# A change to a kernel

A Trainium2 kernel in raw Bass. Each change is traced through the code before it is run; then its result is given, and at the end why.

## The inputs

From the reference program:

~~~python
D_MODEL = 1024
BATCH = 1
SEQ = 512
DEPTH = 1
DEC_BATCH = 8
DEC_SEQ = 4
PAST_LEN = 4096
PAGE_SIZE = 128
N_BRANCH = 4
BRANCH_W = D_MODEL // N_BRANCH
GDN_H = 4
GDN_DK = 64
GDN_DV = BRANCH_W // GDN_H
HG_H = 4
HG_DK = 64
HG_DV = BRANCH_W // HG_H
SSD_H = 8
SSD_P = BRANCH_W // SSD_H
SSD_N = 64
SSD_G = 2
ML_H = 4
ML_DK = 64
ML_DV = BRANCH_W // ML_H
CONV_K = 4
CHUNK = 64
D_FF = -(-8 * D_MODEL // (3 * 256)) * 256
EPS = 1e-6
NEG = -1e30
GDN_CONV_W = 2 * GDN_H * GDN_DK + GDN_H * GDN_DV
SSD_CONV_W = SSD_H * SSD_P + 2 * SSD_G * SSD_N
IN_SPLITS = (GDN_CONV_W, GDN_H * GDN_DV, GDN_H, GDN_H,
             HG_H * HG_DK, HG_H * HG_DK, HG_H * HG_DV, HG_H * HG_DV,
             SSD_H * SSD_P, SSD_CONV_W, SSD_H,
             ML_H * ML_DK, ML_H * ML_DK, ML_H * ML_DV, ML_H * ML_DV, ML_H, ML_H,
             N_BRANCH * D_MODEL)
kernel_name = 'hybrid_gdn_hgrn2_ssd_mlstm_step'
~~~

The reference program's inputs, by name, type and shape:

~~~text
x_prompt: float32 [1, 512, 1024]
x_sample: float32 [8, 4, 1024]
c_prompt: float32 [1, 1024]
c_sample: float32 [8, 1024]
state_gdn: float32 [1, 8, 4, 64, 64]
state_gdn_conv: float32 [1, 8, 3, 768]
state_hgrn: float32 [1, 8, 4, 64, 64]
state_ssd: float32 [1, 8, 8, 64, 32]
state_ssd_conv: float32 [1, 8, 3, 512]
state_mlstm_c: float32 [1, 8, 4, 64, 64]
state_mlstm_n: float32 [1, 8, 4, 64]
state_mlstm_m: float32 [1, 8, 4]
ada_w: float32 [1, 1024, 6144]
ada_b: float32 [1, 6144]
norm1_w: float32 [1, 1024]
norm2_w: float32 [1, 1024]
w_in: float32 [1, 1024, 7960]
gdn_conv_w: float32 [1, 4, 768]
gdn_conv_b: float32 [1, 768]
gdn_a_log: float32 [1, 4]
gdn_dt_bias: float32 [1, 4]
gdn_norm_w: float32 [1, 64]
hg_lb_logits: float32 [1, 256]
hg_norm_w: float32 [1, 64]
ssd_conv_w: float32 [1, 4, 512]
ssd_conv_b: float32 [1, 512]
ssd_a_log: float32 [1, 8]
ssd_dt_bias: float32 [1, 8]
ssd_d: float32 [1, 8]
ssd_norm_w: float32 [1, 256]
ml_b_i: float32 [1, 4]
ml_b_f: float32 [1, 4]
ml_norm_w: float32 [1, 64]
w_branch: float32 [1, 4, 256, 1024]
w_out: float32 [1, 1024, 1024]
ffn_w_in: float32 [1, 1024, 5632]
ffn_w_out: float32 [1, 2816, 1024]
final_norm_w: float32 [1024]
~~~

## The kernel

This version passes the check below. Parts that the changes do not touch are left out, as marked.

~~~python
from contextlib import ExitStack
import numpy as np
import concourse.bass as bass
from concourse import mybir
F32 = mybir.dt.float32
F32R = mybir.dt.float32r
U32 = mybir.dt.uint32
ALU = mybir.AluOpType
ACT = mybir.ActivationFunctionType
AX = mybir.AxisListType
P = 128
D = 1024
KD = D // P
T = 512
B0, C0, SCR = 5120, 8704, 11264
NB, ND = 8, 4
NS = NB * ND
TA = T + NS
HN = TA // 2
NT = T // P
FF = 2816
KF = FF // P
DK = 64
# ... lines 24 to 33 left out
GQ, GK, GV, GZ, HQ, HF, HI, HG, SZ, SX, SB, SC, MQ, MK, MV, MO = 0, 2, 4, 6, 8, 10, 12, 14, 16, 18, 20, 21, 22, 24, 26, 28
BR = [GV, GV + 1, HI, HI + 1, SX, SX + 1, MV, MV + 1]
CONV_G, CONV_S = [0, 1, 2, 3, 4, 5], [18, 19, 20, 21]
R_G, R_S, R_M, NR, R_I, R_B = 4, 32, 64, 96, 96, 100
T_G, T_S, T_M, NCOL = 0, 4, 12, 16
# ... lines 39 to 42 left out
Z_TILES = [2 * g + c for g in Z_ORDER for c in range(2)]
LAG = 8
PIECE = KF // 2 * P
M_GATE = len(Z_TILES)
M_WOUT = M_GATE + 4 * KD
M_FFA = M_WOUT + KD
# ... lines 49 to 74 left out
class Chain:
    def __init__(self, sem, stages):
        self.sem, self.stages = sem, stages
        self.at = {(t, name): n for n, (t, name, _) in enumerate(stages)}
# ... lines 79 to 82 left out
    def after(self, eng, t, name):
        eng.wait_ge(self.sem, self.at[(t, name)] + 1)
# ... lines 85 to 210 left out
    at = {c: 0 for c in chains}
# ... lines 212 to 298 left out
def trunk(nc, A, O):
    ctx = ExitStack()
    with ctx:
        ctx.enter_context(nc.allow_non_contiguous_dma(reason="state vectors, a few KB"))
        def sb(name, shape):
            return ctx.enter_context(nc.sbuf_tensor(name, shape, F32))
        def sem(name):
            return ctx.enter_context(nc.semaphore(name))
        ps = ctx.enter_context(nc.psum_tensor("ps", [P, 8, 512], F32))
# ... lines 308 to 321 left out
        MTr = sb("MTr", [P, TA])
        kg = sb("kg", [P, 2, TA])
        S_g = sb("S_g", [P, 2, DK])
        S_h = sb("S_h", [P, 2, DK])
        S_s = sb("S_s", [P, 4, 32])
        S_cn = sb("S_cn", [P, 2, 2, DK])
        S_c, S_n = S_cn[:, 0], S_cn[:, 1]
        Q_n = sb("Q_n", [P, 2, NB])
# ... lines 330 to 332 left out
        twice = [("ring", [P, R, SLOT]),
# ... lines 334 to 336 left out
                 ("high", [P, KD, TA])]
        guards = [nc.sbuf_tensor(name, shape, F32) for name, shape in twice]
        ring, hT, pj, scr, _ = (g.__enter__() for g in guards)
        for g in reversed(guards):
            g.__exit__(None, None, None)
        ring_parts, hT_parts, pj_parts, scr_parts, h_hi = (ctx.enter_context(nc.sbuf_tensor(name + "_parts", shape, F32R)) for name, shape in twice)
# ... lines 343 to 349 left out
        Q_s, Q_g, Q_h, Q_c = (pj[:, f:f + 2, :].rearrange("k a n -> k (a n)")[:, 0:1024].rearrange("k (p b v) -> k p b v", p=2, b=NB)
# ... lines 351 to 373 left out
        h_lo = hT_parts[:, :, :]
# ... lines 375 to 382 left out
        f_hi = [pj_parts[:, i, :] for i in range(8)] + [h_hi[:, i, :] for i in range(8)] + [h_lo[:, i, :] for i in range(KF - 16)]
# ... lines 384 to 388 left out
        def piece(m):
            if m < M_GATE:
                n, e = first["z"] + m // 2, m % 2
                return n, ring[:, n % R, :].rearrange("p (k c) -> p k c", k=KD)[:, :, e * P:(e + 1) * P]
            if m < M_WOUT:
                n, e = first["gate"] + (m - M_GATE) // 2, m % 2
                return n, ring[:, n % R, :].rearrange("p (k e c) -> p k e c", k=KD, e=2)[:, :, e, :]
            if m < M_FFA:
                n, e = first["wout"] + (m - M_WOUT) // 2, m % 2
                return n, ring[:, n % R, :].rearrange("p (k c) -> p k c", k=KD)[:, :, e * P:(e + 1) * P]
            if m < M_FFB:
                n, e = first["ffa"] + (m - M_FFA) // 2, m % 2
                return n, ring[:, n % R, :].rearrange("p (k e c) -> p k e c", k=KD, e=2)[:, :, e, :]
            n = first["ffb"] + m - M_FFB
            return n, ring[:, n % R, 0:PIECE].rearrange("p (k c) -> p k c", c=P)
        def parts(m):
            n = KD if m < M_FFB else KF // 2
            return (b[m % 2][:, 0:n * P].rearrange("p (k c) -> p k c", c=P) for b in (w_hi, w_lo))
# ... lines 407 to 416 left out
        d_q = {n: sem(f"d_q_{n}") for n in ("gdn", "hgrn", "ssd", "mlstm")}
# ... lines 418 to 420 left out
        w_split_hi, w_split = sem("w_split_hi"), sem("w_split")
        w_done = sem("w_done")
        gate_read = sem("gate_read")
        act_hi, act_split = sem("act_hi"), sem("act_split")
        normed = sem("normed")
        high_done = sem("high_done")
        z_ready = sem("z_ready")
        q_out = {n: sem(f"q_out_{n}") for n in ("ssd", "gdn", "hgrn", "mlstm")}
# ... lines 429 to 437 left out
        x_done, x_read = sem("x_done"), sem("x_read")
        tile_read = sem("tile_read")
        lin_done, lin_read = sem("lin_done"), sem("lin_read")
        stored = sem("stored")
        pre_s, gdn_s, hgrn_s, rest_s, mid_s = sem("pre"), sem("gdn"), sem("hgrn"), sem("rest"), sem("mid")
# ... lines 443 to 449 left out
        hgrn = Chain(hgrn_s, [s for t in (PRE, *PAIRS) for s in hgrn_stages(t)])
        rest = Chain(rest_s, [s for t in (PRE, *tiles) for s in ssd_stages(t)] + [s for t in tiles for s in mlstm_stages(t)])
        order = shared_order({"g": gdn.stages, "h": hgrn.stages, "s": rest.stages})
        mid = [("mod2", "dve")]
        for n in range(4):
            mid += [(f"o_sq{n}", "dve"), (f"o_ss{n}", "pe"), (f"o_rs{n}", "act")]
        mid += [("up", "pe"), ("upc", "dve"), ("ss2", "pe"), ("rs2", "act"), ("ffa", "pe"), ("ffac", "dve"), ("ss3", "pe"),
                ("rs3", "act"), ("cols3", "pe"), ("colc3", "dve")]
        mid = Chain(mid_s, [(0, n, e) for n, e in mid])
        phases = [("ada1", 8), ("window", len(MIX_ORDER) + 16), ("z", len(Z_ORDER)), ("gate", 16), ("wout", 4), ("ffa", 22), ("ffb", 16)]
# ... lines 460 to 476 left out
        tiles_before = {"wout": 0, "ffa": 8, "ffb": 30}
        def landed(eng, slot, n):
            if isinstance(n, int):
# ... lines 480 to 484 left out
        def _(sp):
# ... lines 486 to 492 left out
            def load(kind, slot, idx):
# ... lines 494 to 508 left out
                elif kind == "ffa":
# ... lines 510 to 540 left out
            for at, c0, w in ((R_G, C_GA, 4), (R_S, C_DT, 8), (R_M, C_MF, 4), (R_B, C_GB, 4), (R_I, C_MI, 4)):
                sp.dma_start(wsm[:, :, at:at + w], kp("w_in")[:, :, c0:c0 + w]).then_inc(d_wsm, 16)
            for at, name, c in ((R_G, "gdn_dt_bias", 0), (R_S, "ssd_dt_bias", 0), (R_M, "ml_b_f", 0),
                                (R_G, "gdn_a_log", 1), (R_S, "ssd_a_log", 1), (R_M, "ml_b_i", 2)):
# ... lines 545 to 548 left out
            for n in range(8, len(loads)):
# ... lines 550 to 556 left out
                if n == 11:
                    pre.after(sp, 0, "xc7")
                    sp.dma_start(x_out, part(0, KD * TA)).then_inc(d_xout, 16)
                    sp.dma_start(s_hist[0:3 * NB, :], A["state_ssd_conv"][0].rearrange("b k c -> (b k) c")).then_inc(d_hist, 16)
                    pre.after(sp, 0, "norm1")
                    sp.wait_ge(d_xout, 16)
                    sp.dma_start(g_hist[0:3 * NB, :], A["state_gdn_conv"][0].rearrange("b k c -> (b k) c")).then_inc(d_hist, 16)
                if n == 14:
                    for p in range(2):
                        for q in range(2):
                            at, h = slice(q * DK, (q + 1) * DK), 2 * p + q
                            for Qx, name, d in ((Q_g, "state_gdn", "gdn"), (Q_h, "state_hgrn", "hgrn")):
                                sp.dma_start(Qx[at, p], A[name][0, :, h].rearrange("b k v -> k b v")).then_inc(d_q[d], 16)
                            sp.dma_start(Q_n[at, p, :], A["state_mlstm_n"][0, :, h].rearrange("b k -> k b")).then_inc(d_q["mlstm"], 16)
# ... lines 571 to 573 left out
            rest.after(sp, NT, "s_statec")
            for p in range(2):
                for q in range(2):
                    sp.dma_start(Q_c[q * DK:(q + 1) * DK, p], A["state_mlstm_c"][0, :, 2 * p + q].rearrange("b k v -> k b v")).then_inc(d_q["mlstm"], 16)
            stored_at = [0]
            def store(dst, src):
                sp.dma_start(dst, src).then_inc(stored, 16)
                stored_at[0] += 16
            def heads(dst, S):
                for p in range(2):
                    for q in range(2):
                        store(dst[2 * p + q], S[q * DK:(q + 1) * DK, p])
            def qheads(dst, S, name):
                for p in range(2):
                    for q in range(2):
                        sp.dma_start(dst[:, 2 * p + q].rearrange("b k v -> k b v"), S[q * DK:(q + 1) * DK, p]).then_inc(q_out[name], 16)
            def lift_weights(d):
                if d >= 2:
                    sp.wait_ge(lin_done, 4 * (d - 1))
                sp.dma_start(wb_slot[d % 2], A["w_branch"][0].rearrange("n (k p) c -> p (n k) c", p=P)[:, :, d * P:(d + 1) * P]).then_inc(d_wb[d % 2], 16)
            for g in range(2):
# ... lines 595 to 624 stand in the diff
            for idx in range(R):
                sp.wait_ge(w_split, M_GATE + 2 * (counts["gate"] - R + idx) + 2)
                load("wout", slot_of("wout", idx), idx)
                if idx % 2 == 0:
                    lift_weights(6 + idx // 2)
            for idx in range(R):
                sp.wait_ge(w_split, M_WOUT + 2 * idx + 2)
                load("ffa", slot_of("ffa", idx), idx)
            with sp.Fori(0, 4) as i:
                for r in range(R):
                    sp.wait_ge(w_split, i * (2 * R) + (M_FFA + 2 * r + 2))
                    load("ffa", slot_of("ffa", r), i * R + (R + r))
            for idx in range(5 * R, counts["ffa"]):
                sp.wait_ge(w_split, M_FFA + 2 * (idx - R) + 2)
                load("ffa", slot_of("ffa", idx), idx)
            for idx in range(R):
                sp.wait_ge(w_split, M_FFB - 2 * (R - idx) + 2)
                load("ffb", slot_of("ffb", idx), (idx % 2, idx // 2))
            with sp.Fori(0, 3) as i:
                for r in range(R):
                    sp.wait_ge(w_split, i * R + (M_FFB + r + 1))
                    load("ffb", slot_of("ffb", r), (r % 2, i * 2 + (2 + r // 2)))
            for t in range(NT + 1):
# ... lines 648 to 650 left out
                store(O[0][0, t * P:(t + 1) * P, :] if t < NT else O[1].rearrange("b t d -> (b t) d"), yt)
            sp.wait_ge(stored, stored_at[0])
            for name, n in (("ssd", 8), ("gdn", 4), ("hgrn", 4), ("mlstm", 4)):
# ... lines 654 to 657 left out
        def _(pool):
# ... lines 659 to 663 left out
            for S in (S_g, S_h, S_s):
                pool.memset(S[:, :, :], 0.0)
            pool.memset(S_cn[:, :, :, :], 0.0)
            pool.drain().then_inc(zeroed, 1)
            for chain, name, tl, po, so, d in ((gdn, "g_tailc", g_tail, O[3], O[11], d_tail_g), (rest, "s_tailc", s_tail, O[6], O[14], d_tail_s)):
                chain.after(pool, PRE, name)
                pool.dma_start(po[0, 0], tl[NS - 3:NS, :]).then_inc(d, 16)
                for b in range(NB):
                    r0 = NS + ND * b + 1
                    pool.dma_start(so[0, b], tl[r0:r0 + 3, :]).then_inc(d, 16)
        @block.tensor
        def _(pe):
# ... lines 676 to 691 left out
            pre.after(pe, 0, "ctc")
            for d in range(KD):
# ... lines 694 to 700 left out
                for h in range(2):
                    last = mm(ps[:, 4 + h, 0:HN], ones, hT[:, d, h * HN:(h + 1) * HN], d == 0, d == KD - 1)
# ... lines 703 to 710 left out
            def sum_squares(d, n):
                pe.wait_ge(squared, n + d + 1)
                for h in range(2):
                    last = mm(ps[:, 4 + h, 0:HN], ones, pair_buf[d % 2][:, h * HN:(h + 1) * HN], d == 0, d == KD - 1)
                last.then_inc(summed, 1)
            def three(out, wh, wl, hi, lo, start, stop):
                mm(out, wh, hi, start, False)
                mm(out, wl, hi, False, False)
                return mm(out, wh, lo, False, stop)
            def unit_part(u, part_):
# ... lines 721 to 724 left out
                if kind == "mix":
# ... lines 726 to 728 left out
                    wh, (_, wl) = mix_hi(e), mix_weights(v, e)
                    for k in range(4 * e, 4 * e + 4):
                        if v == 0 and h == 0:
                            pe.wait_ge(h_split, k + 2)
                        c = slice(h * HN, (h + 1) * HN)
                        last = three(ps[:, bank, 0:HN], wh[:, k % 4, :], wl[:, k % 4, :], h_hi[:, k, c], h_lo[:, k, c], k == 0, k == KD - 1)
# ... lines 735 to 752 left out
            def half(q):
                return slice(q * DK, (q + 1) * DK)
            def block(t, j, b):
                return slice((t + j) * P + b * DK, (t + j) * P + (b + 1) * DK)
# ... lines 757 to 762 left out
            def q_products(bank, col, Qt, qs):
                for p in range(2):
                    for b in range(NB):
                        for q in range(2):
                            at = col + p * NS + ND * b
                            last = mm(ps[half(q), bank + q, at:at + ND], Qt[half(q), p, b, :], qs[half(q), p, ND * b:ND * b + ND],
                                      False, p == 1 and b == NB - 1)
                return last
            def gdn_pe():
# ... lines 772 to 776 left out
                for n in range(4):
                    gdn.begin(pe, PRE, f"g_l2_{n}")
                    for h in range(2):
                        last = mm(ps[:, 4 + h, 0:HN], b64, part(544 * n, TA)[:, h * HN:(h + 1) * HN])
# ... lines 781 to 783 left out
                for t in PAIRS[:-1]:
                    c = slice(t * P, (t + 2) * P)
# ... lines 786 to 790 left out
                    if t == 0:
                        rest.after(pe, PRE, "s_rcolc2")
                    for j in range(2):
                        for p in range(2):
                            at = slice(j * 256 + p * P, j * 256 + (p + 1) * P)
# ... lines 796 to 850 left out
                c = slice(T, TA)
# ... lines 852 to 922 left out
                outputs(t, 4, lambda h: g_u[0:w, h * DK:(h + 1) * DK], D_, S_g, Q_g, qs, 0).then_inc(gdn_s, 1)
# ... lines 924 to 1038 left out
            def hgrn_pe():
# ... lines 1040 to 1045 left out
                for t in PAIRS[:-1]:
# ... lines 1047 to 1080 left out
                    for n, S in enumerate((S_h, S_h1, S_h2, S_h3)):
                        j, b = n // 2, n % 2
                        for p in range(2):
                            for q in range(2):
                                col = j * P + p * DK
                                last = mm(ps[half(q), 6 + b, col:col + DK], S[half(q), p, :], f(hQ)[half(q), p, block(0, j, b)], False, j == 1 and p == 1)
# ... lines 1087 to 1089 left out
                c = slice(T, TA)
# ... lines 1091 to 1106 left out
                outputs(t, 6, lambda h: hV[0:w, h * DK:(h + 1) * DK], hD[0:w, 0:4 * w].rearrange("m (h l) -> m h l", h=4),
                        S_h, Q_h, f(hQ), 0).then_inc(hgrn_s, 1)
# ... lines 1109 to 1112 left out
            def rest_pe():
                rest.begin(pe, PRE, "s_w")
                pe.wait_ge(h_split, KD + 1)
                for h in range(2):
                    c = slice(h * HN, (h + 1) * HN)
                    for k in range(KD):
                        last = three(ps[:, 2 + h, 0:HN], wsm_hi[:, k, :], wsm_lo[:, k, :], h_hi[:, k, c], h_lo[:, k, c], k == 0, k == KD - 1)
# ... lines 1120 to 1134 left out
                for t in range(NT + 1):
                    w = P if t < NT else NS
                    c = slice(t * P, t * P + w)
                    l = DK if t < NT else NS
                    tok = lambda r: slice(t * P + r.start, t * P + r.stop)
# ... lines 1140 to 1162 left out
                    if t < NT:
# ... lines 1164 to 1179 left out
                        for b, S in enumerate((S_s, S_s1)):
                            for j in range(4):
                                for g in range(2):
                                    last = mm(ps[32 * j:32 * j + 32, 2 + g, 384 + b * DK:384 + (b + 1) * DK], S[half(g), j, :],
# ... lines 1184 to 1193 left out
                    for b in range(NB):
                        for j in range(4):
                            for g in range(2):
                                last = mm(ps[32 * j:32 * j + 32, 2 + g, ND * b:ND * b + ND], Qs(Q_s)[half(g), j, b, :],
                                          qs[half(g), j, ND * b:ND * b + ND], False, b == NB - 1)
# ... lines 1199 to 1208 left out
                for t in range(NT + 1):
                    w = P if t < NT else NS
                    c = slice(t * P, t * P + w)
# ... lines 1212 to 1219 left out
                    for p in range(2):
                        last = bcast2(ps[:, 3, p * w:(p + 1) * w], R_M + 2 * p, 1, Er[0:NR, c])
# ... lines 1222 to 1225 left out
                    for q in range(2):
                        for p in range(2):
                            for r in blocks_of(t):
                                last = mm(ps[r, 2, (2 * q + p) * l:(2 * q + p + 1) * l], pick(R_M + 2 * p + q, l),
# ... lines 1230 to 1235 left out
                    if t < NT:
# ... lines 1237 to 1240 left out
                        state_outputs(2, (S_c, S_cn1[:, 0]), f(bQ))
                        state_outputs(2, (S_n, S_cn1[:, 1]), f(bQ), P).then_inc(rest_s, 1)
                        yield
                    else:
                        rest.begin(pe, t, "m_out")
                        pe.wait_ge(d_q["mlstm"], 128)
                        vals = lambda h: bV[0:w, h * DK:(h + 1) * DK]
                        on = lambda h: ones[0:w, 0:DK]
                        outputs(t, 2, vals, v(bD), S_c, Q_c, f(bQ), 0)
                        outputs(t, 2, on, v(bD), S_n, Q_n[:, :, :].unsqueeze(3).to_broadcast([P, 2, NB, DK]), f(bQ), 256).then_inc(rest_s, 1)
                        yield
                    rest.begin(pe, t, "m_den")
                    for p in range(2):
                        last = bcast2(ps[:, 2, p * w:(p + 1) * w], R_M + 2 * p, 1, Vr[0:NR, c])
# ... lines 1255 to 1272 left out
            def product(m, bank, hi, lo, start=True, stop=True, at=None, tiles_split=None, tiles=act_split):
                pe.wait_ge(w_split, (m if at is None else at) + 1)
                wh, wl = parts(m)
                n = len(hi)
                for k in range(n):
                    if tiles_split is not None:
                        pe.wait_ge(tiles, tiles_split + k + 1)
                    for h in range(2):
                        c = slice(h * HN, (h + 1) * HN)
                        o = ps[:, bank + h, 0:HN]
                        mm(o, wh[:, k, :], hi[k][:, c], start and k == 0, False)
                        mm(o, wl[:, k, :], hi[k][:, c], False, False)
                        last = mm(o, wh[:, k, :], lo[k][:, c], False, stop and k == n - 1)
                last.then_inc(w_done, 1)
            h_parts = [h_hi[:, k, :] for k in range(KD)], [h_lo[:, k, :] for k in range(KD)]
            for k in range(M_WOUT + LAG):
                if k < M_WOUT:
                    if k >= 2:
                        pe.wait_ge(gate_read, k - 1)
                    product(k, 2 * (k % 2), *h_parts)
                if 2 <= k < 6:
                    n = k - 2
                    mid.begin(pe, 0, f"o_ss{n}")
                    for f in range(2):
                        for h in range(2):
                            last = mm(ps[:, 4 + 2 * f + h, 0:HN], ones if n == 2 else b64, rms[n][f][:, h * HN:(h + 1) * HN])
                    last.then_inc(mid_s, 1)
                if k >= M_GATE + LAG:
                    j = k - M_GATE - LAG
# ... lines 1302 to 1306 left out
                    if j >= 2:
                        pe.wait_ge(lin_read, j - 1)
                    for h in range(2):
                        for kk in range(2):
                            last = mm(ps[:, 4 + 2 * (j % 2) + h, 0:HN], wb_slot[d % 2][:, 2 * n + kk, :],
                                      pj[:, BR[2 * n + kk], h * HN:(h + 1) * HN], kk == 0, kk == 1)
                    last.then_inc(lin_done, 1)
            pe.drain().then_inc(mid_s, 1)
            mid.begin(pe, 0, "ss2")
            for j in range(KD):
                if j >= 2:
                    pe.wait_ge(tile_read, tiles_before["wout"] + j - 1)
                product(M_WOUT + j, 2 * (j % 2), m_hi, m_lo, tiles_split=0 if j == 0 else None)
                if j:
                    sum_squares(j - 1, 0)
            sum_squares(KD - 1, 0)
            pe.drain().then_inc(mid_s, 1)
            mid.begin(pe, 0, "ffa")
            pe.wait_ge(act_split, KD + 1)
            def ffa(idx, par):
# ... lines 1327 to 1339 stand in the diff
            pe.drain().then_inc(mid_s, 1)
            def ffb(d, par, kind):
                if kind == "later":
                    pe.wait_ge(tile_read, d + (tiles_before["ffb"] - 1))
                for e in range(2):
# ... lines 1345 to 1352 stand in the diff
            for d in range(2, KD):
                ffb(d, d % 2, "later")
                sum_squares(d - 1, KD)
            def turn(t, bank, k0=0):
                w = P if t < NT else NS
                for k in range(k0, KD):
                    if t == 0:
                        pe.wait_ge(y_ready, k + 1)
                    last = tr(ps[0:w, bank + k // 4, (k % 4) * P:(k % 4 + 1) * P], xT[:, k, t * P:t * P + w])
                last.then_inc(y_done, 1)
            turn(0, Y_BANK[0])
            sum_squares(KD - 1, KD)
            pe.drain().then_inc(mid_s, 1)
            pe.wait_ge(tile_read, tiles_before["ffb"] + KD)
            turn(1, Y_BANK[1])
            turn(2, Y_BANK[2])
            mid.begin(pe, 0, "cols3")
            for t in range(NT + 1):
                w = P if t < NT else NS
                last = mm(ps[0:w, 4, t:t + 1], rstd[0:1, t * P:t * P + w], ones[0:1, 0:1])
# ... lines 1373 to 1378 left out
        def _(act):
# ... lines 1380 to 1402 left out
            rsqrt(pre, "rs1", two(rstd[:, :]), ps[:, 4:6, 0:HN], 1.0 / D)
# ... lines 1404 to 1416 left out
            act.activation(h_hi[:, :, T:TA], hT[:, :, T:TA], ACT.Copy).then_inc(h_split_hi, 1)
            for k in range(KD):
                act.wait_ge(normed, k + 2)
                act.activation(h_hi[:, k, 0:T], hT[:, k, 0:T], ACT.Identity, bias=mod[:, k, 0:1]).then_inc(h_split_hi, 1)
            act.drain().then_inc(pre_s, 1)
            def read_group(g):
# ... lines 1423 to 1425 left out
                if kind == "mix":
# ... lines 1427 to 1429 left out
                    act.activation(pj[:, f, h * HN:(h + 1) * HN], ps[:, h, 0:HN], ACT.Copy).then_inc(x_read, 1)
# ... lines 1431 to 1435 left out
            def gdn_act():
# ... lines 1437 to 1440 left out
                for n in range(4):
                    gdn.begin(act, PRE, f"g_l2r{n}")
                    x = part(2176 + 544 * n, TA)
                    act.activation(two(x), ps[:, 4:6, 0:HN], ACT.Ln, bias=colp[:, 3:4])
# ... lines 1445 to 1468 left out
            def hgrn_act():
# ... lines 1470 to 1477 left out
                rest.after(act, PRE, "s_w")
                for m in range(2):
                    act.activation(kg[:, m, :], pj[:, HF + m, :], ACT.Sigmoid, scale=-1.0)
# ... lines 1481 to 1505 left out
            def rest_act():
# ... lines 1507 to 1513 left out
                act.activation(two(Vr[0:32, :]), ps[R_I:P, 2:4, 0:HN], ACT.Sigmoid)
# ... lines 1515 to 1525 left out
                act.activation(Vr[R_M:NR, :], MTr[R_M:NR, :], ACT.Exp, scale=-1.0)
# ... lines 1527 to 1546 left out
            def high(m, at=None, n_at=None):
                n, src = piece(m)
                landed(act, n % R, n if n_at is None else n_at)
                if m >= 2:
                    act.wait_ge(w_done, (m if at is None else at) + (-1))
                hi, _ = parts(m)
                act.activation(hi, src, ACT.Copy).then_inc(w_split_hi, 1)
            rest.after(act, NT, "m_normc")
            high(0)
            hgrn.after(act, NT, "h_statec")
            high(1)
            def z_out(m):
                act.wait_ge(w_done, m + 1)
                act.wait_ge(q_out[("gdn", "hgrn")[m // 2]], 64)
                act.activation(two(pj[:, Z_TILES[m], :]), ps[:, 2 * (m % 2):2 * (m % 2) + 2, 0:HN], ACT.Copy).then_inc(gate_read, 1)
            def gate_out(k):
                act.wait_ge(w_done, M_GATE + k + 1)
                if k >= len(gates):
                    act.wait_ge(lin_read, k - len(gates) + 1)
                act.activation(two(gates[k % len(gates)]), ps[:, 2 * (k % 2):2 * (k % 2) + 2, 0:HN], ACT.Sigmoid).then_inc(gate_read, 1)
            def merged_high(d):
                act.wait_ge(merged, d + 1)
# ... lines 1569 to 1574 stand in the diff
                if m < M_GATE:
                    z_out(m)
                else:
                    gate_out(m - M_GATE)
                if n >= 0:
                    mid.begin(act, 0, f"o_rs{n}")
                    for f in range(2):
                        act.activation(two(rms[n][f]), ps[:, 4 + 2 * f:6 + 2 * f, 0:HN], ACT.Ln,
                                       scale=1.0 / (P if n == 2 else DK), bias=colp[:, 3:4])
                    act.drain().then_inc(mid_s, 1)
                    for f in range(2):
# ... lines 1586 to 1596 stand in the diff
                    act.wait_ge(branch_ready, 1)
                high(M_GATE + k + 2)
                gate_out(k)
                if k >= LAG + 4 and (k - LAG) % 4 == 0 and k < 4 * KD - 3:
                    merged_high((k - LAG) // 4 - 1)
            for d in range((4 * KD - 4 - LAG) // 4, 6):
                merged_high(d)
            act.wait_ge(lin_done, 4 * KD - 3)
            merged_high(6)
            merged_high(7)
            for j in range(KD):
                high(M_WOUT + j + 2)
            rsqrt(mid, "rs2", two(rstd[:, :]), ps[:, 4:6, 0:HN], 1.0 / D)
            act.wait_ge(normed, KD + 2)
            act.activation(h_hi[:, :, T:TA], hT[:, :, T:TA], ACT.Copy).then_inc(high_done, 1)
            for k in range(KD):
                act.wait_ge(normed, KD + k + 3)
                act.activation(h_hi[:, k, 0:T], hT[:, k, 0:T], ACT.Identity, bias=mod[:, 24 + k, 0:1]).then_inc(high_done, 1)
            def ff_act(i, r, last=False):
                e = r % 2
                m = M_FFA + 2 * ((r + 1) % R) if not last else M_FFB
                for q in range(2):
                    at = i * 2 + (M_FFA + 2 + q)
                    high(m + q, at=at, n_at=i + (first["ffa"] + 1) if not last else None)
                    if q == 0:
                        act.wait_ge(w_done, i * 2 + (M_FFA + 1))
                        act.wait_ge(lin_read, i + (4 * KD - 1))
                        act.activation(two(pair_buf[e][:, :]), ps[:, 2 * e:2 * e + 2, 0:HN], ACT.Silu).then_inc(tile_read, 1)
# ... lines 1625 to 1631 left out
            mid.after(act, 0, "ffac")
            for k in range(8, KF):
                act.activation(f_hi[k], pj[:, 8 + k, :], ACT.Copy).then_inc(act_hi, 1)
            with act.Fori(0, 3) as i:
                for r in range(R):
                    high(M_FFB + (2 + r) % R, at=i * R + (M_FFB + 2 + r), n_at=i * R + (first["ffb"] + 2 + r))
            for q in range(2):
                high(M_FFB + 14 + q)
            rsqrt(mid, "rs3", two(rstd[:, :]), ps[:, 4:6, 0:HN], 1.0 / D)
            mid.after(act, 0, "colc3")
# ... lines 1642 to 1646 left out
        def _(dve):
# ... lines 1648 to 1668 left out
            for b in (MTr, Vr):
# ... lines 1670 to 1679 left out
            def ada_bias(c0, c1):
                return vt[:, V_ADAB + c0:V_ADAB + c1].unsqueeze(2).to_broadcast([P, c1 - c0, 9])
# ... lines 1682 to 1689 left out
            def coefficients(w0, c0):
                ts(coef[:, :, :], mod[:, c0 + KD:c0 + 2 * KD, :], 1.0, None, ADD)
                tt(coef[:, :, :], coef[:, :, :], vt[:, w0:w0 + KD].unsqueeze(2).to_broadcast([P, KD, 9]), MUL)
            def normalise_samples(x, c0):
                hs = hT[:, :, T:TA]
                h4 = hs.rearrange("p k (b t) -> p k b t", t=ND)
                tt(hs, x[:, :, T:TA], rstd[:, T:TA].unsqueeze(1).to_broadcast([P, KD, NS]), MUL)
                for b in range(NB):
                    c = slice(ND * b, ND * b + ND)
                    dve.tensor_tensor(hs[:, :, c], hs[:, :, c], coef[:, :, 1 + b:2 + b].to_broadcast([P, KD, ND]), MUL)
                dve.drain()
                for b in range(NB):
                    c = slice(ND * b, ND * b + ND)
                    dve.tensor_tensor(hs[:, :, c], hs[:, :, c], mod[:, c0:c0 + KD, 1 + b:2 + b].to_broadcast([P, KD, ND]), ADD)
# ... lines 1704 to 1715 left out
            dve.tensor_tensor(h_lo[:, :, T:TA], hT[:, :, T:TA], h_hi[:, :, T:TA].bitcast(F32), SUB).then_inc(h_split, 1)
            for k in range(KD):
# ... lines 1718 to 1720 left out
                dve.scalar_tensor_tensor(out=h_lo[:, k, 0:T], in0=hT[:, k, 0:T], scalar=mod[:, k, 0:1],
                                         in1=h_hi[:, k, 0:T].bitcast(F32), op0=ADD, op1=SUB).then_inc(h_split, 1)
            def tail_copies(feats, bank, tl, spad):
# ... lines 1724 to 1729 left out
                for m, f in enumerate(feats):
                    dve.tensor_copy(sp7[:, m, :, 3:7], pj[:, f, T:TA].rearrange("p (b t) -> p b t", t=ND))
            def conv(f, acc, hist7, w_, b_):
                sa = acc[:, T:TA].rearrange("p (b t) -> p b t", t=ND)
# ... lines 1734 to 1763 left out
            def rest_pre():
# ... lines 1765 to 1771 left out
                ts(two(z), ps[0:NR, 2:4, 0:HN], colp[0:NR, 0:1], cst[0:NR, K_SGN:K_SGN + 1], ADD, MUL)
# ... lines 1773 to 1790 left out
                m4 = slice(R_M, R_M + 4)
                iv = t2
                cp(two(iv[R_M:NR, :]), ps[R_I:P, 2:4, 0:HN])
                ts(iv[R_M:NR, :], iv[R_M:NR, :], colp[R_M:NR, 2:3], None, ADD)
                dve.tensor_tensor_scan(MTr[m4, 0:T], t1[m4, 0:T], iv[m4, 0:T], 0.0, ADD, ALU.max)
# ... lines 1796 to 1798 left out
                cp(isq[:, :, 1:5], iv[m4, T:TA].rearrange("p (b t) -> p b t", t=ND))
                dve.memset(fsq, -BIG)
                dve.drain()
                cp(fsq[:, :, 1:5], t1[m4, T:TA].rearrange("p (b t) -> p b t", t=ND))
# ... lines 1803 to 1806 left out
                cp(MTr[m4, T:TA].rearrange("p (b t) -> p b t", t=ND), osq.rearrange("p (b t) -> p b t", t=5)[:, :, 1:5])
                dve.tensor_copy(mp[m4, DK:T].rearrange("p (n l) -> p n l", l=DK),
                                MTr[m4, DK - 1:T - 1:DK].unsqueeze(2).to_broadcast([4, T // DK - 1, DK]))
                dve.tensor_copy(mp[m4, T:TA].rearrange("p (b t) -> p b t", t=ND), isq[:, :, 0:1].to_broadcast([4, NB, ND]))
# ... lines 1811 to 1815 left out
                tt(Rr[m4, :], Rr[m4, :], MTr[m4, :], SUB)
                tt(Er[0:NR, :], Rr[0:NR, :], mp, ADD)
                for c0, n, l in ((0, T // DK, DK), (T, NB, ND)):
# ... lines 1819 to 1823 left out
                ts(Vr[R_M:NR, :], Vr[R_M:NR, :], 1e38, None, ALU.min)
# ... lines 1825 to 1827 left out
                for n in range(3):
                    rest.begin(dve, PRE, f"s_rcolc{n}")
                    for t in range(2 * n, min(2 * n + 2, NT + 1)):
                        w = P if t < NT else NS
                        for r0, c0, m in ((R_G, T_G, 4), (R_S, T_S, 8), (R_M, T_M, 4)):
# ... lines 1833 to 1845 left out
            def hgrn_pre():
# ... lines 1847 to 1851 left out
                rest.after(dve, PRE, "s_w")
                dve.tensor_copy(hrow2[0:1, 0:256].rearrange("o (h v) -> o h v", v=32), hrow[0:1, 256:264].unsqueeze(2).to_broadcast([1, 8, 32]))
# ... lines 1854 to 1896 left out
            def decays(t, w, D, bank, row, chain):
# ... lines 1898 to 1903 left out
                dve.tensor_tensor(D4, D4, neg(t).unsqueeze(1).to_broadcast([w, 4, l]), ADD).then_inc(chain.sem, 1)
# ... lines 1905 to 1922 left out
            def gdn_dve():
                yield from gdn_pre()
                for t in PAIRS[:-1]:
# ... lines 1926 to 1951 left out
                    dve.tensor_tensor(D_, D_, neg(t).unsqueeze(1).to_broadcast([P, 8, DK]), ADD).then_inc(gdn_s, 1)
# ... lines 1953 to 2036 left out
            def gdn_prompt_dve(t):
                heads = lambda x: x.rearrange("m (p q v) -> m q p v", p=2, q=2)
                for j in range(2):
                    c = slice((t + j) * P, (t + j + 1) * P)
                    for b in range(2):
                        r = half(b)
                        gdn.begin(dve, t, f"g_uc{j}{b}")
                        dve.tensor_tensor(heads(g_ub[b][r, :]), ps[r, 4:6, 0:P].rearrange("m q (p v) -> m q p v", p=2),
                                          heads(g_w[r, j * 256:(j + 1) * 256]), ADD)
# ... lines 2046 to 2049 left out
                        grow(S_g[:, :, :], eG[:, :, e:e + 1].to_broadcast([P, 2, DK]),
# ... lines 2051 to 2060 left out
            def hgrn_dve():
                yield from hgrn_pre()
                for t in PAIRS:
                    w, m, l, a = (2 * P, P, DK, 4) if t < NT else (NS, NS, NS, 2)
                    c = slice(t * P, t * P + w)
                    f = lambda b: b[:, 0:2 * w].rearrange("k (p l) -> k p l", p=2)
                    heads = lambda b: b[0:m, 0:2 * a * l].rearrange("m (q a l) -> m q a l", q=2, a=a)
                    score = ps[0:m, 6:8, 0:a * l].rearrange("m q (a l) -> m q a l", a=a)
                    every = lambda x: x.unsqueeze(1).unsqueeze(1).to_broadcast([m, 2, a, l])
                    g = pj[:, HF:HF + 2, c]
                    E_ = f(hEf)
                    def level_diff(n):
                        s = LEVELS[n]
                        x, e = (b.rearrange("k p (b i) -> k p b i", i=2 * s) for b in (g, E_))
                        mid = x[:, :, :, s - 1:s].to_broadcast([P, 2, w // (2 * s), s])
                        dve.tensor_tensor(e[:, :, :, 0:s], mid, x[:, :, :, 0:s], SUB)
                        dve.tensor_tensor(e[:, :, :, s:2 * s], x[:, :, :, s:2 * s], mid, SUB)
                    hgrn.begin(dve, t, "h_diag")
                    dve.tensor_tensor(heads(hD), score, every(in_block(K_ID64, t)), MUL)
# ... lines 2080 to 2082 left out
                    for n in levels_of(t):
# ... lines 2084 to 2092 left out
                        dve.copy_predicated(heads(hD), every(in_block(K_M64 + n * DK, t).bitcast(U32)), score)
                        if n != levels_of(t)[-1]:
                            level_diff(n + 1)
                        else:
                            i = DK if t < NT else ND
# ... lines 2098 to 2118 left out
                    if t < NT:
                        states = (S_h, S_h1, S_h2, S_h3, S_h)
# ... lines 2121 to 2127 left out
                        carry(S_h, S_h3, eH, 3)
# ... lines 2129 to 2140 left out
                    hgrn.begin(dve, t, "h_statec")
                    grow(Q_h[:, :, :, :], eH[:, :, :].unsqueeze(3).to_broadcast([P, 2, NB, DK]),
# ... lines 2143 to 2145 left out
            def rest_dve():
                yield from rest_pre()
                for t in range(NT + 1):
                    w = P if t < NT else NS
                    c = slice(t * P, t * P + w)
# ... lines 2151 to 2156 left out
                    heads = lambda kind, n: col(t, kind, T_S, 8, w, n).rearrange("m (g j) l -> m g j l", g=2)
                    dve.tensor_tensor(D24, ps[0:w, 2:4, 0:4 * l].rearrange("m g (j l) -> m g j l", j=4), heads(0, l), SUB)
                    dve.drain()
                    dve.tensor_tensor(D8, D8, neg(t).unsqueeze(1).to_broadcast([w, 8, l]), ADD)
# ... lines 2161 to 2163 left out
                    dve.tensor_tensor(D24, D24, ps[0:w, 2:4, 0:l].unsqueeze(2).to_broadcast([w, 2, 4, l]), MUL)
                    dve.tensor_tensor(bKd[0:w, :].rearrange("m (g j n) -> m g j n", g=2, j=4),
                                      ps[0:w, 2, 128:256].rearrange("m (g n) -> m g n", g=2).unsqueeze(2).to_broadcast([w, 2, 4, DK]),
                                      heads(1, DK), MUL)
# ... lines 2168 to 2174 left out
                    dve.tensor_tensor(bQ[:, 0:4 * w].rearrange("k (j l) -> k j l", j=4), E4,
                                      pj[:, SC, c].unsqueeze(1).to_broadcast([P, 4, w]), MUL)
# ... lines 2177 to 2182 left out
                    if t < NT:
                        for b, (S, S_next) in enumerate(((S_s, S_s1), (S_s1, S_s))):
                            rest.begin(dve, t, f"s_outc{b}")
                            tt(S_next[:, :, :], S[:, :, :], eR[:, :, b:b + 1].to_broadcast([P, 4, 32]), MUL)
# ... lines 2187 to 2207 left out
                    for j in range(4):
                        grow(Qs(Q_s)[:, j], eR[:, j, :].unsqueeze(2).to_broadcast([P, NB, 32]),
# ... lines 2210 to 2212 left out
                for t in range(NT + 1):
                    w = P if t < NT else NS
                    c = slice(t * P, t * P + w)
# ... lines 2216 to 2240 left out
                    if t < NT:
                        for b, (S, S_next) in enumerate(((S_cn, S_cn1), (S_cn1, S_cn))):
                            rest.begin(dve, t, f"m_outc{b}")
                            for p in range(2):
                                dve.scalar_tensor_tensor(out=S_next[:, :, p, :], in0=S[:, :, p, :], scalar=eR[:, p, b:b + 1],
# ... lines 2246 to 2270 left out
                    if t == NT:
                        rest.begin(dve, t, "m_statec")
                        grow(Q_c[:, :, :, :], eR[:, 0:2, :].unsqueeze(3).to_broadcast([P, 2, NB, DK]),
# ... lines 2274 to 2276 left out
                        rest.begin(dve, t, "m_normc")
                        grow(Q_n[:, :, :], eR[:, 0:2, :], ps[:, 2, 0:2 * NB].rearrange("k (p b) -> k p b", p=2), None, rest)
# ... lines 2279 to 2286 left out
            mid.begin(dve, 0, "mod2")
            gdn.after(dve, NT, "g_statec")
            hgrn.after(dve, NT, "h_statec")
            rest.after(dve, NT, "m_normc")
            dve.wait_ge(x_read, GROUPS)
            tt(mod[:, 16:48, :], mod[:, 16:48, :], ada_bias(16, 48), ADD)
            done(mid)
            def low(m, at=None):
                _, src = piece(m)
                hi, lo = parts(m)
                dve.wait_ge(w_split_hi, (m if at is None else at) + 1)
                dve.tensor_tensor(lo, src, hi.bitcast(F32), SUB).then_inc(w_split, 1)
            for m in range(3):
                low(m)
            for n in range(4):
                gate_t = (GZ, HG, SZ, MO)[n]
                mid.begin(dve, 0, f"o_sq{n}")
                if n == 2:
                    dve.wait_ge(z_ready, 2)
                for f in range(2):
                    o = pj[:, BR[2 * n + f], :]
                    if n == 2:
                        tt(o, o, pj[:, gate_t + f, :], MUL)
                    dve.tensor_tensor(rms[n][f], o, o, MUL)
                done(mid)
                low(n + 3)
            for n in range(4):
                gate_t = (GZ, HG, SZ, MO)[n]
                dve.wait_ge(rms_ready, n + 1)
                for f in range(2):
                    o = pj[:, BR[2 * n + f], :]
                    wn = (V_GN, V_HN, V_SN + f, V_MN)[n]
                    stt(o, o, vt[:, wn:wn + 1], rms[n][f], MUL, MUL)
                low(n + 7)
# ... lines 2321 to 2327 stand in the diff
                dve.drain().then_inc(branch_ready, 1)
            low(11)
            low(12)
            def merged_low(d):
                dve.wait_ge(act_hi, d + 1)
                dve.tensor_tensor(m_lo[d], merged_t(pj, d), m_hi[d].bitcast(F32), SUB).then_inc(act_split, 1)
            for k in range(4 * KD):
                if M_GATE + k + LAG + 1 < M_WOUT + 2:
                    low(M_GATE + k + LAG + 1)
                dve.wait_ge(lin_done, k + 1)
                dve.wait_ge(gate_read, M_GATE + k + 1)
                lift = ps[:, 4 + 2 * (k % 2):6 + 2 * (k % 2), 0:HN]
                gate_t = two(gates[k % len(gates)])
                out = merged_t(pj, k // 4)
                if k % 4 == 0:
                    dve.tensor_tensor(two(out), gate_t, lift, MUL).then_inc(lin_read, 1)
                    dve.drain()
                else:
                    dve.tensor_tensor(two(Rr[:, :]), gate_t, lift, MUL).then_inc(lin_read, 1)
                    dve.drain()
# ... lines 2348 to 2353 left out
            mid.begin(dve, 0, "upc")
            done(mid)
# ... lines 2356 to 2358 left out
            def residual(pieces, d, c0):
                par = d % 2
                dve.wait_ge(w_done, pieces)
                gt = mod[:, c0 + d, :]
                n1 = T - HN
                dve.scalar_tensor_tensor(out=xT[:, d, 0:HN], in0=ps[:, 2 * par, 0:HN], scalar=gt[:, 0:1], in1=xT[:, d, 0:HN], op0=MUL, op1=ADD)
                dve.scalar_tensor_tensor(out=xT[:, d, HN:T], in0=ps[:, 2 * par + 1, 0:n1], scalar=gt[:, 0:1], in1=xT[:, d, HN:T], op0=MUL, op1=ADD)
                m = Rr[:, 0:NS].rearrange("p (b t) -> p b t", t=ND)
                tt(m, ps[:, 2 * par + 1, n1:HN].rearrange("p (b t) -> p b t", t=ND), gt[:, 1:9].unsqueeze(2).to_broadcast([P, NB, ND]), MUL)
                dve.tensor_tensor(xT[:, d, T:TA], xT[:, d, T:TA], Rr[:, 0:NS], ADD)
                dve.drain().then_inc(tile_read, 1)
# ... lines 2370 to 2378 left out
            mid.after(dve, 0, "rs2")
# ... lines 2380 to 2383 left out
            dve.tensor_tensor(h_lo[:, :, T:TA], hT[:, :, T:TA], h_hi[:, :, T:TA].bitcast(F32), SUB).then_inc(act_split, 1)
            for k in range(KD):
# ... lines 2386 to 2388 left out
                dve.scalar_tensor_tensor(out=h_lo[:, k, 0:T], in0=hT[:, k, 0:T], scalar=mod[:, 24 + k, 0:1],
                                         in1=h_hi[:, k, 0:T].bitcast(F32), op0=ADD, op1=SUB).then_inc(act_split, 1)
            def ff_dve(i, r, last=False):
                e = r % 2
                m = M_FFA + 2 * ((r + 1) % R) if not last else M_FFB
                low(m, at=i * 2 + (M_FFA + 2))
                low(m + 1, at=i * 2 + (M_FFA + 3))
                dve.wait_ge(tile_read, i + (tiles_before["ffa"] + 1))
                dve.wait_ge(w_done, i * 2 + (M_FFA + 2))
                out = pj[:, 8 + i, :] if isinstance(i, int) else pj[:, bass.ds(i + 8, 1), :].rearrange("p o n -> p (o n)")
                dve.tensor_tensor(two(out), two(pair_buf[e][:, :]), ps[:, 4 + 2 * e:6 + 2 * e, 0:HN], MUL).then_inc(lin_read, 1)
# ... lines 2400 to 2402 left out
            def ff_low(k):
                dve.wait_ge(act_hi, KD + k + 1)
                dve.tensor_tensor(f_lo[k], pj[:, 8 + k, :], f_hi[k].bitcast(F32), SUB).then_inc(act_split, 1)
# ... lines 2406 to 2409 left out
            mid.begin(dve, 0, "ffac")
            done(mid)
# ... lines 2412 to 2421 left out
            mid.begin(dve, 0, "colc3")
# ... lines 2423 to 2425 left out
            done(mid)
# ... lines 2427 to 2458 left out
_OUTS = [(1, T, D), (NB, ND, D)] + _state_shapes(1) + _state_shapes(NB)
# ... lines 2460 to 2472 left out
~~~

## The check

Each version is built for the chip and then run in the instruction-level simulator with its race detector on. The run must end, and the outputs must be finite and agree with the reference within bounds. A version can fail by a data race, a semaphore race, a deadlock, NaN or inf, wrong values, a read of memory that it has not written, or a refusal by the build. The simulator fills memory that was never written with NaN and refuses most reads of bytes that still belong to an earlier tile. The race detector takes semaphore waits and drains, with what follows from them, as order. Queue order serves between TensorE's matmuls and transposes, except in the row-tile case below; on another engine it does not order a compute instruction's write after an earlier compute instruction's read, whatever the distance. It also counts as data races, when nothing orders them, two engines on one PSUM bank and 32-partition quadrant, reads included; two matmuls from different row tiles of one tiling mode into one bank and quadrant; and two Pool instructions in which different Q7 cores both read or both write the same 16 partitions, the cores being counted from each operand's start partition. A wait on an engine's compute instruction covers its earlier compute instructions. Most reads of SBUF or PSUM bytes last written under another tensor's name are refused, padding included.

## Change 1, to the kernel above

~~~diff
--- before.py
+++ after.py
@@ -595,30 +595,32 @@
                 for j in range(4):
                     sp.dma_start(O[13][0, :, 4 * g + j].rearrange("b n v -> n b v"), Qs(Q_s)[g * DK:(g + 1) * DK, j]).then_inc(q_out["ssd"], 16)
                     store(O[5][0, 0, 4 * g + j], S_s[g * DK:(g + 1) * DK, j])
-            hgrn.after(sp, NT, "h_statec")
-            lift_weights(0)
-            qheads(O[12][0], Q_h, "hgrn")
-            heads(O[4][0, 0], S_h)
             gdn.after(sp, NT, "g_statec")
             qheads(O[10][0], Q_g, "gdn")
-            heads(O[2][0, 0], S_g)
-            rest.after(sp, NT, "m_normc")
-            lift_weights(1)
-            qheads(O[15][0], Q_c, "mlstm")
-            heads(O[7][0, 0], S_c)
-            for p in range(2):
-                for q in range(2):
-                    store(O[16][0, :, 2 * p + q].rearrange("b k -> k b"), Q_n[q * DK:(q + 1) * DK, p, :])
-                    store(O[8][0, 0, 2 * p + q].unsqueeze(1), S_n[q * DK:(q + 1) * DK, p, 0:1])
-            store(O[9][0].rearrange("o h -> h o"), MTr[R_M:R_M + 4, T - 1:T])
-            store(O[17][0].rearrange("b h -> h b"), MTr[R_M:R_M + 4, T + ND - 1:TA:ND])
+            hgrn.after(sp, NT, "h_statec")
+            qheads(O[12][0], Q_h, "hgrn")
             for idx in range(counts["gate"]):
                 if idx < 2:
                     sp.wait_ge(x_done, TILE_DONE[EARLY + 2 * idx + 1])
                 else:
                     sp.wait_ge(w_split, 2 * idx - 2)
                 load("gate", slot_of("gate", idx), idx)
+                if idx == 1:
+                    lift_weights(0)
+                    rest.after(sp, NT, "m_normc")
+                    lift_weights(1)
+                    qheads(O[15][0], Q_c, "mlstm")
+                if idx in (2, 3, 4):
+                    out, S = ((4, S_h), (2, S_g), (7, S_c))[idx - 2]
+                    heads(O[out][0, 0], S)
+                if idx in (5, 6):
+                    p = idx - 5
+                    for q in range(2):
+                        store(O[16][0, :, 2 * p + q].rearrange("b k -> k b"), Q_n[q * DK:(q + 1) * DK, p, :])
+                        store(O[8][0, 0, 2 * p + q].unsqueeze(1), S_n[q * DK:(q + 1) * DK, p, 0:1])
                 if idx == 7:
+                    store(O[9][0].rearrange("o h -> h o"), MTr[R_M:R_M + 4, T - 1:T])
+                    store(O[17][0].rearrange("b h -> h b"), MTr[R_M:R_M + 4, T + ND - 1:TA:ND])
                     sp.dma_start(part(0, KD * TA), x_out).then_inc(d_xin, 16)
                 if idx >= 8 and idx % 2 == 0:
                     lift_weights(idx // 2 - 2)
@@ -1327,13 +1329,21 @@
                 later = not isinstance(idx, int) or idx >= 2
                 if later:
                     pe.wait_ge(tile_read, idx + (tiles_before["ffa"] - 1))
-                product(M_FFA, 2 * par, *h_parts, at=idx * 2 + M_FFA,
-                        tiles_split=KD + 1 if isinstance(idx, int) and idx == 0 else None)
+                product(M_FFA, 2 * par, *h_parts, at=idx * 2 + M_FFA)
                 if later:
                     pe.wait_ge(lin_read, idx + (4 * KD - 1))
                 product(M_FFA + 1, 4 + 2 * par, *h_parts, at=idx * 2 + (M_FFA + 1))
-            for idx in range(2):
-                ffa(idx, idx)
+            pe.wait_ge(w_split, M_FFA + 2)
+            for k in range(KD):
+                pe.wait_ge(act_split, KD + 2 + k)
+                for e in range(2):
+                    wh, wl = parts(M_FFA + e)
+                    for h in range(2):
+                        c = slice(h * HN, (h + 1) * HN)
+                        last = three(ps[:, 4 * e + h, 0:HN], wh[:, k, :], wl[:, k, :], h_hi[:, k, c], h_lo[:, k, c], k == 0, k == KD - 1)
+                    if k == KD - 1:
+                        last.then_inc(w_done, 1)
+            ffa(1, 1)
             with pe.Fori(0, KF // 2 - 1) as i:
                 for r in range(2):
                     ffa(i * 2 + (2 + r), r)
@@ -1345,8 +1355,8 @@
                     c = slice(11 * e, 11 * e + 11)
                     product(M_FFB + e, 2 * par, f_hi[c], f_lo[c], e == 0, e == 1, at=d * 2 + (M_FFB + e),
                             tiles_split=2 * KD + 1 + 11 * e if kind == "first" else None)
-            mid.after(pe, 0, "ffac")
             for d in range(2):
+                pe.wait_ge(tile_read, tiles_before["ffb"] + (d - 1))
                 ffb(d, d, "first" if d == 0 else "second")
                 if d:
                     sum_squares(d - 1, KD)
@@ -1569,6 +1579,8 @@
                 act.activation(m_hi[d], merged_t(pj, d), ACT.Copy).then_inc(act_hi, 1)
             for z in (SZ, SZ + 1):
                 act.activation(pj[:, z, :], pj[:, z, :], ACT.Silu).then_inc(z_ready, 1)
+            for z in (MO, MO + 1):
+                act.activation(pj[:, z, :], pj[:, z, :], ACT.Sigmoid).then_inc(z_ready, 1)
             for m in range(M_GATE + 2):
                 n = m - 2
                 high(m + 2)
@@ -1586,11 +1598,11 @@
                         act.activation(rms[n][f], rms[n][f], ACT.Exp, scale=-0.5)
                     act.drain().then_inc(rms_ready, 1)
             act.drain()
+            high(M_GATE + 4)
+            gate_out(2)
             for z in (GZ, GZ + 1, HG, HG + 1):
                 act.activation(pj[:, z, :], pj[:, z, :], ACT.Silu).then_inc(z_ready, 1)
-            for z in (MO, MO + 1):
-                act.activation(pj[:, z, :], pj[:, z, :], ACT.Sigmoid).then_inc(z_ready, 1)
-            for k in range(2, 4 * KD):
+            for k in range(3, 4 * KD):
                 if k == GBUF.index(SB):
                     act.wait_ge(q_out["mlstm"], 64)
                 if k == len(GBUF):
@@ -2321,7 +2333,7 @@
             for n in range(4):
                 gate_t = (GZ, HG, SZ, MO)[n]
                 if n != 2:
-                    dve.wait_ge(z_ready, (4, 6, 2, 8)[n])
+                    dve.wait_ge(z_ready, (6, 8, 2, 4)[n])
                     for f in range(2):
                         o = pj[:, BR[2 * n + f], :]
                         tt(o, o, pj[:, gate_t + f, :], MUL)
~~~

### Trace

1. Hunks in order.
 - SP: `heads`, the `Q_n`/`S_n` stores and the `MTr` stores move into the gate loop. gdn is awaited before hgrn, gate loads 0 and 1 come before the wait on `m_normc`, and `lift_weights(0/1)` follow load 1.
 - PE ffa: tile 0 is written out with k outermost, on banks 0, 1, 4, 5, with `w_split`, `act_split`, `w_done`.
 - PE ffb: `mid.after(pe, 0, "ffac")` becomes a `tile_read` wait per d.
 - ACT: the MO sigmoids go before the z loop, and `high(M_GATE + 4)`, `gate_out(2)` go before the GZ/HG Silus.
 - DVE: the `z_ready` targets become (6, 8, 2, 4).

2. SP, progress. `("gdn", "hgrn")[m // 2]` limits M_GATE to 4, so z is pieces 0..3 and gate idx holds pieces 4+2idx and 5+2idx. Gate 2 waits `w_split` >= 2, gate 3 >= 4, gate 7 >= 12. Could SP now hold back something that it waits for? Before `m_normc`, SP issues both `qheads` and gate loads 0 and 1. The printed mLSTM stages ask for `d_q["mlstm"]` 128, whose DMAs precede this block. ACT's `z_out` needs `q_out` 64 for gdn and hgrn, both issued earlier on SP. Then `w_split` 2 comes from `low(0)`, `low(1)`, fed by `high(0)`, `high(1)` and z loads made earlier. No cycle.

3. SP, late reads. `S_h` is stored at idx 2, `S_g` at 3, `S_c` at 4, `Q_n`/`S_n` at 5 and 6, `MTr` at 7. Does a later write hit them? The `sb(...)` lines give `S_g`, `S_h`, `S_cn`, `Q_n` and `MTr` their own tensors. Printed writes to them end at `g_statec`, `h_statec`, `m_normc`, and SP has passed all three by idx 2. The old stores raised only the `stored` semaphore, and no printed compute line waits on it. The tuple (4, S_h), (2, S_g), (7, S_c) matches the removed output numbers, and the total of `stored` is the same at the end.

4. SP, gate loads 0 and 1 without `m_normc`. They keep `sp.wait_ge(x_done, TILE_DONE[EARLY + 2 * idx + 1])`. Is that the last read of their slots? The gate-2 wait frees z0's slot, so the ring has four slots, and gates 0 and 1 displace the last two window units. `EARLY` and `TILE_DONE` are in left-out lines. The printed guard names a finished PE tile per load, two tiles per unit, which is the right form. PE finishing a tile implies that its weight splits were made. The remaining doubt is whether another user of their two slots was covered only by `m_normc`; no printed line shows one.

5. `lift_weights(0)` still follows hgrn `h_statec`, and `lift_weights(1)` still follows `m_normc`. `q_out["mlstm"]` also stays behind `m_normc`. These orders are kept.

6. PE ffa tile 0. The old waits were `w_split` M_FFA+1 and M_FFA+2, and per k `act_split` KD+1+k+1. The new ones are `w_split` M_FFA+2 and `act_split` KD+2+k: for k=0 it is 10, k=3 it is 13, k=7 it is 17. DVE gives 8 in `merged_low`, 1 for the samples, then 8, in all 17. Does asking for both weight pieces first deadlock? ACT's `high(M_WOUT + j + 2)` at j=7 is piece M_FFA+1, and it waits `w_done` >= M_FFA, which is met by the last wout product. `ff_dve` starts at M_FFA+2, so M_FFA+1 is split before it; its line is left out. Nothing there can depend on ffa's `w_done`.

7. Banks: `4 * e + h` gives 0, 1 for e=0 and 4, 5 for e=1, the same as 2*par and 4+2*par at par 0. Four groups are open at once, but each has its own bank, so a start flag clears no other group's bits (the Trainium skill, "PSUM — Partial Sum Buffer", puts the cleared region at the bank and written quadrants). Banks 4 and 5 were read by `rs2`, and `act_split` >= 10 stands behind it. Per k, the three terms match `product`.

8. `w_done`: at k=7, e=0 increments after its h=1 matmul, then e=1. Values are M_FFA+1, M_FFA+2. `high(M_FFA+2)` waits M_FFA+1 and overwrites buffer 0; all reads of it by e=0 are issued before that increment, and matmuls complete in program order (the Trainium skill, "TensorE: Matmul & The Clock Gate"). ACT's Silu then reads banks 0 and 1 while PE may still write 5. No shared bank. `ffa(1, 1)` takes banks 2, 3 and 6, 7 as before.

9. ffb. `tile_read` is 8 from wout plus 22 Silus, 30 in all. d=0 waits 29, which is the Silu of idx 20 having read banks 0 and 1. d=1 waits 30, idx 21, banks 2 and 3. d=2 waits 31. Can another increment satisfy 29 or 30? DVE's next ones need ffb products, so no.

10. What else did `ffac` order? `sum_squares(0, KD)` writes banks 4 and 5, read by DVE's ffa multiply of idx 20. It waits `squared` >= 9, whose data need `residual(0)`, after all of `ff_dve` on DVE. The operands wait `act_split` 18 up to 39. From `f_hi[8]` on, ACT writes only after `mid.after(act, 0, "ffac")`, so PE's ss3 increment of `mid_s` stays behind ffac's. PE's own drain for stage ffa precedes ffb, so DVE can reach ffac. Closed.

11. ACT/DVE `z_ready`. The new order is SZ 1, 2; MO 3, 4; GZ 5, 6; HG 7, 8. DVE waits 6 for GZ, 8 for HG, 4 for MO, and 2 for SZ in the `o_sq2` part. All match. Is MO filled by then? The z phase has only four tiles, tied to gdn and hgrn, so MO comes from a mix group as SZ does, copied by ACT in `read_group`. ACT's waits on `m_normc` and `h_statec` lie behind chain stages with drains, and SZ stands at the same place.

12. `high(8)` and `gate_out(2)`. The z loop ends with `high(7)`, `gate_out(1)`, so k=2 keeps its order. `high(8)` waits `w_done` 7: product 6 needs `w_split` 7, from `low(6)` at n=3 of the first DVE loop, and `gate_read` 5, from `gate_out(0)`. Met without any `z_ready` above 2, which the SZ Silus before the z loop give. Then `low(7)` to `low(10)` wait on `rms_ready` and `high(10)` at k=4. No cycle.

13. The skipped k=2 trip: if `GBUF.index(SB)` were 2, `q_out["mlstm"]` would be missed and `gate_out(2)` could overwrite `Q_c` under its store. The list is left out; nothing printed puts SB third.

14. Weighing. Bank, count and cycle checks all close. The riskiest new accesses are the gate loads 0 and 1 before `m_normc`, held by the `x_done` wait, and ffb's early start on banks 0 and 1, held by `tile_read` 29. Residual doubt lies in the unprinted `TILE_DONE` and `GBUF`, and would be a data race. The forecast is a pass.

Verdict before the run: it passes the check (chance of passing: 77 in 100).

### Result

The version failed with a data race.

~~~text
RaceCondition: Single-core race (core 0)
READ(pj) without proper synchronization with prior op WRITE(pj) which is Activation instruction #248, but this READ is only synchronized with Activation instructions through #247.
Prior Instruction I-9309 : ACT Activation wait:S[x_done]>=67 out=[dt.float32@pj_set+15776:[[16320, 128], [1, 272]]] in=[dt.float32@ps_set:[[4096, 128], [1, 272]], 0, 1, 0] func=ActivationFunctionType.Copy  update:S[x_read]++1
Current Instruction I-9321 : ACT Activation out=[dt.float32@pj_set+15776:[[16320, 128], [1, 544]]] in=[dt.float32@pj_set+15776:[[16320, 128], [1, 544]], 0, 1, 0] func=ActivationFunctionType.Sigmoid  update:S[z_ready]++1
~~~

## Trying a fix

The message sets an ACT Copy that writes `pj` at 15776, 272 columns, against a later ACT Sigmoid that reads 544 columns there. Since 15776 / 544 = 29, this is `MO + 1`. The Copy, I-9309 and ACT instruction #248, is the one in `read_group` that raises `x_read`; the Sigmoid's order reaches only #247. Change 1 moved `for z in (MO, MO + 1)` ahead of the gate loop, and so ahead of the `act.drain()` that closes it. Step 11 trusted the chain waits and SZ's place, but they do not cover this late Copy. A repair must order ACT's finished copies before the sigmoids. A drain directly before the MO loop does so for both tiles and halves and keeps the early position. The GZ/HG Silus still follow the later drain.

~~~diff
--- before.py
+++ after.py
@@ -1580,4 +1580,5 @@
             for z in (SZ, SZ + 1):
                 act.activation(pj[:, z, :], pj[:, z, :], ACT.Silu).then_inc(z_ready, 1)
+            act.drain()
             for z in (MO, MO + 1):
                 act.activation(pj[:, z, :], pj[:, z, :], ACT.Sigmoid).then_inc(z_ready, 1)
~~~

The drain completes every `read_group` Copy before either MO Sigmoid reads its tile, so #248 and any Copy after it are covered. It raises no semaphore, so the `z_ready` targets 6, 8, 2, 4 stand, and it waits only for earlier ACT work, so it adds no cycle. The first fault may hide a later one: the early gate loads, the place of SB in `GBUF`, or ffb's `tile_read` waits. The printed orders for these look sound, so a pass is likely. Chance of passing: 85 in 100.

The patched version passed the check.

The run confirms that ordering ACT's copies before the MO sigmoids closes the race; the patched version was not run on a chip. The patch cures the fault. The drain holds those sigmoids behind all earlier ACT work, not only behind the Copies. An ACT wait on `x_read` could likely serve too. The try's "ahead of the gate loop" is wrong: the sigmoids already preceded it, and moved ahead of `for m in range(M_GATE + 2)`, the z loop. The try also calls the printed orders for the remaining risks sound, but `EARLY`, `TILE_DONE` and `GBUF` stand in left-out lines; for those only the run speaks.

## Why change 1 failed

The deciding rule is the check's: waits and drains order, and queue order on ScalarE does not. The chain waits before `high(0)` and `high(1)` cover other stages, not ACT's own latest copy. In the passing kernel the MO sigmoids followed the z loop, with its drains, and a last `act.drain()`.

On a chip the harm is unclear and was not run. The Trainium skill ("VectorE: DVE Perf Modes") measures stale same-engine reads, one of them on ScalarE, and says an intervening DVE op removes them. Here `high(0)`, `high(1)` and the Silus likely lie between, but no such result is given for ScalarE.

The trace in hindsight. Step 11 went wrong. It counted `z_ready` correctly, then asked "Is MO filled by then?" and closed on waits that "lie behind chain stages with drains, and SZ stands at the same place". It assumed that whatever orders the SZ copies orders the MO copies too. SZ is tiles 16 and 17 and MO is 28 and 29, separate copies. Between the `m_normc` wait and the moved loop ACT has `high(0)`, `high(1)` and the Silus, with no drain. The removed position, after the z loop's drains and the last `act.drain()`, showed what the move gave up.

Step 14 ranked the gate loads and ffb as the riskiest accesses and left out the MO move. The recounted figures hold: `act_split` 17, `tile_read` 29 and 30, `w_done` 7. Step 13's doubt about `GBUF` was not the reported fault, and the patched version passes with that order unchanged.

To carry over. When an operation on an engine other than TensorE moves earlier on its own queue, find the last write by the same engine to each tile it reads, and name the drain or the waited semaphore between the two; a wait on another engine's stage supplies it only where that stage is itself ordered after the write, and the safety of a neighbouring tile does not supply it.
